# A change to a kernel

A Trainium2 kernel in raw Bass. Each change is traced through the code before it is run; then its result is given, and at the end why.

## The inputs

From the reference program:

~~~python
D_MODEL = 1024
BATCH = 1
SEQ = 512
DEPTH = 2
CHUNK = 64
Q_BLOCK = 128
N_MIXERS = 2
SB_HEADS = 16
SB_HEAD_DIM = D_MODEL // SB_HEADS
DIFF_HEADS = 8
DIFF_HEAD_DIM = D_MODEL // (2 * DIFF_HEADS)
DIFF_V_DIM = 2 * DIFF_HEAD_DIM
ROPE_THETA = 500000.0
ROT_DIM = DIFF_HEAD_DIM // 4
D_FF = -(-8 * D_MODEL // (3 * 256)) * 256
EPS = 1e-6
NEG_INF = -1e30
N_SB = (DEPTH + 1) // 2
N_DIFF = DEPTH // 2
DEPTH_2 = 1
NORM_EPS = 1e-6
POOL_WINDOWS = (2, 4, 8, 16)
POOL_GROUPS = 4
POOL_WIDTH = D_MODEL // 2
POOL_GROUP_DIM = POOL_WIDTH // POOL_GROUPS
ATTN_HEADS = 8
ATTN_HEAD_DIM = 64
ATTN_WIDTH = ATTN_HEADS * ATTN_HEAD_DIM
SSD_HEAD_DIM = 64
SSD_WIDTH = D_MODEL
SSD_HEADS = SSD_WIDTH // SSD_HEAD_DIM
SSD_GROUPS = 2
SSD_STATE = 128
SSD_CONV = 4
SSD_CHUNK = 128
SSD_CONV_CH = SSD_WIDTH + 2 * SSD_GROUPS * SSD_STATE
N_BRANCH = 3
FFN_DIM = 2816
FFN_CONV = 3
IN_TOTAL = sum(IN_SPLITS)
_drawn_inputs = setup_inputs
def setup_inputs(seed=0):
    out = dict(first_inputs(seed))
    for name, value in second_inputs(seed + 1).items():
        if name != "x":
            out[name + "_2"] = value
    return out
def setup_inputs(seed=0):
    import zlib
    import numpy as np
    out = dict(_drawn_inputs(seed))
    spreads = {}
    factors = {'q_norm': 4.804,
     'k_norm': 4.826,
     'lambda_k1': 175.104,
     'lambda_q2': 6.997,
     'lambda_k2': 8.0,
     'sub_norm': 4.884,
     'norm_mix_2': 4.574,
     'ssd_conv_b_2': 6.147,
     'ssd_norm_2': 23.5,
     'norm_ffn_2': 6.045,
     'ffn_conv_b_2': 6.19,
     'norm_final_2': 25.535,
     'lambda_q1': 64.0,
     'ssd_d_2': 64.0,
     'pool_scale_2': 2.715}
    for name, (base, spread) in spreads.items():
        noise = np.random.default_rng([zlib.crc32(name.encode()), seed]).standard_normal(out[name].shape)
        drawn = base * np.exp(spread * noise) if base else spread * noise
        out[name] = jnp.asarray(drawn.astype(out[name].dtype))
    for name, factor in factors.items():
        out[name] = (out[name] * factor).astype(out[name].dtype)
    return out
~~~

## The kernel

This version passes the check below. Parts that the changes do not touch are left out, as marked.

~~~python
import numpy as np
import concourse.bass as bass
from concourse import mybir
from contextlib import ExitStack
P = 128
SEQ = 512
DM = 1024
KT = DM // P
DFF = 2816
FT = DFF // P
NB = SEQ // P
HIDE = -float(2 ** 100)
# ... lines 13 to 18 left out
TABLES = ["ident", "ones", "ones64"]
# ... lines 20 to 23 left out
T_EPS = T_FREQ + 1
# ... lines 25 to 31 left out
X_BC = X_XS + DM
X_DT, X_GATE = 4616, 4632
BC_TILES = (0, 2, 1, 3)
def shape_tables():
    k, q = np.arange(P)[:, None], np.arange(P)[None, :]
    t = {
# ... lines 38 to 46 left out
        "ones64": k // 64 == q // 64,
# ... lines 48 to 66 left out
class At:
    def __init__(self, first, reg=None, step=0):
        self.first, self.reg, self.step = first, reg, step
    def __add__(self, k):
        return At(self.first + k, self.reg, self.step)
    def of(self, times, plus=0):
        k = times * self.first + plus
        return k if self.reg is None else self.reg * (times * self.step) + k
    @property
    def slot(self):
        return self.first % 2
    def half(self):
        return At(self.first // 2, self.reg, self.step // 2)
    def ds(self, size=1):
        return bass.ds(self.of(size), size)
    def ds_from(self, first):
        return bass.ds(self.of(1, first), 1)
    def scale(self, m):
        return At(self.first * m, self.reg, self.step * m)
class Steps:
    def __init__(self, eng, sem, start):
        self.eng, self.sem, self.start, self.n = eng, sem, start, 0
    def did(self, ins):
        ins.then_inc(self.sem, 1)
        self.n += 1
    def settle(self):
        self.eng.wait_ge(self.sem, self.start.of(1, self.n))
# ... lines 94 to 103 left out
def three_blocks(nc, tables, x, positions, attn_norm, w_in, w_out, q_norm, k_norm, lambda_q1, lambda_k1,
# ... lines 105 to 110 left out
    U_QKV, U_WO, U_FF, U_DN = [0, 100], [24, 124], [32, 132, 293], [76, 176, 337]
# ... lines 112 to 119 left out
    with ctx:
        def sem(name):
            return ctx.enter_context(nc.semaphore(name))
# ... lines 123 to 142 left out
        cosT, sinT = fixed("cosT", [P, SEQ]), fixed("sinT", [P, SEQ])
# ... lines 144 to 150 left out
            def new(name, shape, dt=f32):
                t = nc.alloc_sbuf_tensor_at(name, shape, dt, offset=at[0])
                at[0] += 4 * int(np.prod(shape[1:])) + 31 & ~31
                assert at[0] <= nc.sbuf_usable_end, (name, at[0], nc.sbuf_usable_end)
                return t
            return new
        new = place(0)
        x_tok = new("x_tok", [P, NB, DM])
# ... lines 159 to 162 left out
        new = place(0)
        o_hi = new("o_hi", [P, KT, SEQ], f32r)
        o_lo = new("o_lo", [P, KT, SEQ], f32r)
        qb = [new(f"qb{s}", [P, SEQ]) for s in range(2)]
        kb = [new(f"kb{s}", [P, SEQ]) for s in range(2)]
# ... lines 168 to 177 left out
        new = place(mix0)
        q_raw = [new(f"q_raw{j}", [P, SEQ]) for j in range(2)]
        q_sq, q_rs, q_n, q_c = (new(f"q_{k}", [P, SEQ]) for k in ("sq", "rs", "n", "c"))
        cosK, sinK = new("cosK", [P, SEQ]), new("sinK", [P, SEQ])
        prob = [[new(f"prob{s}{m}", [P, SEQ]) for m in range(2)] for s in range(2)]
# ... lines 183 to 188 stand in the diff
        ya_hi, ya_lo = new("ya_hi", [P, 4, SEQ], f32r), new("ya_lo", [P, 4, SEQ], f32r)
        ys_hi, ys_lo = new("ys_hi", [P, KT, SEQ], f32r), new("ys_lo", [P, KT, SEQ], f32r)
        new = place(48 * 1024)
        y_raw = new("y_raw", [P, KT, SEQ])
        new = place(64 * 1024)
        pad = [new(f"pad{s}", [P, 16 + SEQ]) for s in range(3)]
        pdev, pout = new("pdev", [P, SEQ]), new("pout", [P, SEQ])
        new = place(64 * 1024)
# ... lines 197 to 202 left out
        new = place(32 * 1024)
        fprobT = new("fprobT", [P, 2, NB, SEQ])
        new = place(64 * 1024)
# ... lines 206 to 216 left out
        new = place(32 * 1024)
# ... lines 218 to 221 left out
        new = place(91 * 1024)
        fd_z, fd_l = new("fd_z", [48, SEQ]), new("fd_l", [48, SEQ])
        fd_0, fd_c = new("fd_0", [48, SEQ]), new("fd_c", [48, SEQ])
        new = place(103 * 1024)
        grs = [new(f"grs{g}", [P, SEQ]) for g in range(2)]
        new = place(107 * 1024)
        c_fox, c_ssd = new("c_fox", [P, SEQ], f32r), new("c_ssd", [P, SEQ], f32r)
        new = place(109 * 1024)
        w7_hi = [new(f"w7_hi{f}", [P, P], f32r) for f in range(2)]
        w7_lo = [new(f"w7_lo{f}", [P, P], f32r) for f in range(2)]
        new = place(111 * 1024)
        dtT = new("dtT", [P, 2, NB, 16])
        cT = new("cT", [P, NB, 16])
        new = place(64 * 1024)
# ... lines 236 to 238 left out
        new = place(107 * 1024)
        g_sig.append(new("g_sig1", [P, SEQ]))
        m_sum = new("m_sum", [P, SEQ])
        new = place(88 * 1024)
        out_tok = new("out_tok", [P, NB, DM])
        new = place(105 * 1024)
        rs_tok = new("rs_tok", [P, NB])
        new = place(96 * 1024)
        cpad = [new(f"cpad{s}", [P, 2 + SEQ]) for s in range(2)]
        cout = [new(f"cout{s}", [P, SEQ]) for s in range(2)]
        new = place(0)
# ... lines 250 to 256 left out
        S2 = [ctx.enter_context(nc.psum_tensor(f"S{s}", [P, 2, SEQ], f32)) for s in range(2)]
        S = [S2[s // 2][:, s % 2, :] for s in range(4)]
        ob = ctx.enter_context(nc.psum_tensor("ob", [P, SEQ], f32))
        misc = ctx.enter_context(nc.psum_tensor("misc", [P, SEQ], f32))
        second_half = (ob, lin[(V_DN[2] + KT - 2) % 2], lin[(V_DN[2] + KT - 1) % 2], misc)
        def table(name):
            n = TABLES.index(name)
            return tab[:, n * P:(n + 1) * P]
# ... lines 265 to 290 left out
        df_z, df_max, df_p, df_mix = sem("df_z"), sem("df_max"), sem("df_p"), sem("df_mix")
        df_tr, df_copied, df_pv, df_vtr, df_vt = sem("df_tr"), sem("df_copied"), sem("df_pv"), sem("df_vtr"), sem("df_vt")
        df_sq, df_sum, df_rs, df_gain, df_qk = sem("df_sq"), sem("df_sum"), sem("df_rs"), sem("df_gain"), sem("df_qk")
# ... lines 294 to 311 left out
        def out_bank(l, f):
            return {2: (misc, S[0])[l], 3: (S[0], S[1])[l]}.get(f, lin[(V_WO[l] + f) % 2])
# ... lines 314 to 317 left out
        def _(sp):
# ... lines 319 to 322 left out
            def load(u, w, col, kt0=0, kts=KT):
# ... lines 324 to 326 left out
                sp.dma_start(raw[u.slot][:, 0:kts, :], kview(w)[:, kt0:kt0 + kts, bass.ds(col, P)])\
                  .then_inc(raw_in[u.slot], 16)
# ... lines 329 to 350 left out
            load(At(0), w_in[0], 0)
            load(At(1), w_in[0], DM)
# ... lines 353 to 362 left out
            def qkv(layer, pairs, w, u0, cols):
                def one(n, last=None, loaded=0):
                    for j, c in enumerate(cols[loaded:], loaded):
                        load(n.scale(3) + (u0 + j), w, n.of(P, c))
                if u0 == 0:
                    one(At(0), loaded=2)
                    one(At(1))
                by_two(sp, pairs, one, 0 if u0 else 2)
# ... lines 371 to 378 left out
                by_two(sp, FT, one)
            def down(w, u0):
                def one(f, last=None):
                    load(f.scale(3) + u0, w, f.of(P), 0, 8)
                    load(f.scale(3) + (u0 + 1), w, f.of(P), 8, 8)
# ... lines 384 to 390 stand in the diff
            if until == 3:
                w2 = w_in_2[0]
                for g in range(4):
                    load(At(U_POOL + g), w2, P * g)
                u = At(U_FD)
                sp.wait_ge(lo_ready, u.of(1, 1))
                for c, x0, n, s_in in ((0, X_F, 8, fd_in), (32, X_DT, 16, raw_in[u.slot])):
                    sp.dma_start(raw[u.slot][:, :, c:c + n], kview(w2)[:, :, x0:x0 + n]).then_inc(s_in, 16)
                qkv(2, 4, w2, U_FOX, (X_Q, X_Q + 512, X_Q + 1024))
# ... lines 400 to 404 left out
                def merge_tile(f, last=None):
                    for b, (w, kts) in enumerate(((p_pool_2, 4), (p_attn_2, 4), (p_ssd_2, KT))):
                        load(f.scale(6) + (U_MRG + 2 * b), w2, f.of(P, X_GATE + DM * b))
# ... lines 408 to 422 left out
        def _(act):
# ... lines 424 to 426 left out
            def hi(u):
                act.wait_ge(raw_in[u.slot], u.half().of(16, 16))
                act.wait_ge(lin_done, u.of(1, 1))
                act.activation(w_hi[u.slot][:, :, :], raw[u.slot][:, :, :], ACT.Copy).then_inc(hi_ready, 1)
            def squares(v, r):
                act.wait_ge(evac, v.of(1, 1 + CREDIT))
                act.wait_ge(sq_sums, r.of(1, 2))
                act.activation(sq[:, :], xt[r.slot][:, :], ACT.Square).then_inc(sq_ready, 1)
            def token_scale(n, u=None):
# ... lines 436 to 439 left out
                act.activation(rsB[:, :], misc[:, :], ACT.Ln, scale=1.0 / DM, bias=eps_col).then_inc(rs_ready, 1)
                act.wait_ge(rs_ready, 2 * n + 1)
                act.activation(rsB[:, :], rsB[:, :], ACT.Exp, scale=-0.5).then_inc(rs_ready, 1)
            def rotary_and_exps():
                act.wait_ge(prep, PREP_TURN)
                act.activation(sinT[:, :], turn[:, :], ACT.Sin).then_inc(prep_act, 1)
                act.activation(whole[:, :], turn[:, :], ACT.Abs).then_inc(prep_act, 1)
                act.wait_ge(prep_act, 2)
                act.activation(cosT[:, :], whole[:, :], ACT.Sin, scale=-1.0, bias=tab[:, T_HALF_PI:T_HALF_PI + 1])\
# ... lines 449 to 451 left out
                act.activation(lam_sum[:, :], lam_sum[:, :], ACT.Exp).then_inc(prep_act, 1)
                act.activation(cols[32:48, C_A:C_A + 1], cols[32:48, C_A:C_A + 1], ACT.Exp).then_inc(prep_act, 1)
            def stick_breaking(u0):
                def soften(n, g):
# ... lines 456 to 460 left out
                    act.activation(soft_j, soft_j, ACT.Exp, scale=-1.0).then_inc(sb_soft_t, 1)
                    act.wait_ge(sb_soft_t, t.of(3, 2))
                    act.activation(soft_j, soft_j, ACT.Ln, bias=1.0).then_inc(sb_soft_t, 1)
                def weights(n, g):
                    t, j = n.scale(4) + g, NB - 1 - g
                    act.wait_ge(sb_exp_in, t.of(1, 1))
                    act.activation(wgt[:, :, OFF[j]:OFF[j] + SPAN[j]], S2[g % 2][:, :, 0:SPAN[j]], ACT.Exp).then_inc(sb_w, 1)
# ... lines 468 to 491 left out
                by_two(act, KT, pair)
            def differential(u0, v0):
                def exps(n, i):
                    N = P * (i + 1)
# ... lines 496 to 510 stand in the diff
                    act.wait_ge(df_tr, n.of(4, i + 1))
                    act.activation(diffT[:, 0:i + 1, P * i:P * i + P],
                                   misc[:, 0:P * (i + 1)].rearrange("p (j c) -> p j c", c=P), ACT.Copy).then_inc(df_copied, 1)
                def values(n):
                    act.wait_ge(df_vtr, n.of(1, 1))
                    act.activation(vt[n.slot][:, :, :], misc[:, :].rearrange("p (b c) -> p b c", b=NB), ACT.Copy)\
                       .then_inc(df_vt, 1)
                def out_norm(n):
                    act.wait_ge(df_pv, n.of(1, 2))
                    act.activation(o_sq[:, :], ob[:, :], ACT.Square).then_inc(df_osq, 1)
                    act.wait_ge(df_osum, n.of(1, 1))
                    act.activation(o_rs[:, :], S[2][:, :], ACT.Ln, scale=1.0 / P, bias=eps_col).then_inc(df_ors, 1)
                    act.wait_ge(df_ors, n.of(2, 3))
                    act.activation(o_rs[:, :], o_rs[:, :], ACT.Exp, scale=-0.5).then_inc(df_ors, 1)
# ... lines 525 to 551 left out
                        qk_scale(n + 1, 1)
                    out_norm(n)
                    if not last:
                        values(n + 1)
                hi(At(u0 + 2))
# ... lines 557 to 563 stand in the diff
                by_two(act, KT, head)
            def residual_begun(u0, v0, r0):
                def squares_of(f):
                    act.wait_ge(evac, v0 + f + 1 + CREDIT)
                    act.wait_ge(sq_sums, r0 + f + 2)
# ... lines 569 to 596 left out
            def forget_and_dt():
# ... lines 598 to 602 left out
                act.activation(fd_l[:, :], fd_l[:, :], ACT.Exp, scale=-1.0).then_inc(fd_soft, 1)
                act.wait_ge(fd_soft, 2)
                act.activation(fd_l[:, :], fd_l[:, :], ACT.Ln, bias=1.0).then_inc(fd_soft, 1)
                hi(At(U_FOX + 2))
            def decays():
                act.wait_ge(fd_step, FD_SUMS)
                for c in range(NB):
                    act.activation(fd_l[32:48, P * c:P * c + P], fd_c[32:48, P * c:P * c + P], ACT.Exp, scale=-1.0,
                                   bias=fd_c[32:48, P * c + P - 1:P * c + P]).then_inc(fd_dec, 1)
            def forgetting():
                def exps(n, i):
                    N, t = P * (i + 1), 4 * n + i
                    act.wait_ge(fx_max, 2 * t + 2)
                    for a in range(2):
                        act.activation(fprob[i % 2][:, a, 0:N], S2[i % 2][:, a, 0:N], ACT.Exp, bias=fmax[:, i, a:a + 1],
                                       accum_out=fsum[:, i, a:a + 1]).then_inc(fx_p, 1)
# ... lines 619 to 655 left out
            def ssd():
# ... lines 657 to 662 left out
                def group_log(g):
                    act.wait_ge(sd_gs, 4 * g + 4)
                    act.activation(grs[g][:, :], S[3][:, :], ACT.Ln, scale=1.0 / 512, bias=eps_col).then_inc(sd_grs, 1)
                def group_root(g):
                    act.wait_ge(sd_grs, 2 * g + 1)
                    act.activation(grs[g][:, :], grs[g][:, :], ACT.Exp, scale=-0.5).then_inc(sd_grs, 1)
# ... lines 669 to 672 left out
                for n in range(KT):
                    hi(At(U_SSD + 2 * n + 3))
                    for a in range(2):
                        act.wait_ge(sd_dec, 2 * n + a + 1)
                        act.activation(E[a][:, :], S[a][:, :], ACT.Exp).then_inc(sd_E, 1)
                    for a in range(2):
                        for c in range(NB):
                            k = slice(P * c, P * c + P)
                            act.activation(L[a][:, k], S[a][:, k], ACT.Relu, scale=-1.0,
                                           bias=cT[:, c, 2 * n + a:2 * n + a + 1]).then_inc(sd_gap, 1)
                        act.wait_ge(sd_gap, NB * (2 * n + a + 1))
                        act.activation(L[a][:, :], L[a][:, :], ACT.Exp, scale=-1.0).then_inc(sd_L, 1)
# ... lines 685 to 731 left out
            eps_col = tab[:, T_EPS:T_EPS + 1]
# ... lines 733 to 745 left out
            for l in range(min(until, 2)):
                if l == 0:
                    stick_breaking(U_QKV[l])
                else:
                    differential(U_QKV[l], V_QKV[l])
# ... lines 751 to 756 left out
                token_scale(2 * l + 2, None if end else (U_QKV[1], U_POOL)[l])
            if until == 3:
# ... lines 759 to 773 left out
                act.activation(rs_tok[:, :], misc[:, 0:16 * NB:16], ACT.Ln, scale=1.0 / DM, bias=eps_col).then_inc(rs_ready, 1)
                act.wait_ge(rs_ready, 13)
                act.activation(rs_tok[:, :], rs_tok[:, :], ACT.Exp, scale=-0.5).then_inc(rs_ready, 1)
                act.wait_ge(rs_ready, 14)
                for b in range(NB):
                    act.wait_ge(fin_tr, b + 1)
                    act.activation(out_tok[:, b, 0:SEQ], S[b][:, :], ACT.Copy, scale=rs_tok[:, b:b + 1]).then_inc(fin_first, 1)
        @block.vector
        def _(dve):
# ... lines 783 to 791 left out
            def split(u):
                dve.wait_ge(hi_ready, u.of(1, 1))
                dve.tensor_tensor(w_lo[u.slot][:, :, :], raw[u.slot][:, :, :], w_hi[u.slot][:, :, :].bitcast(f32),
# ... lines 795 to 799 left out
            def residual_tile(v, u, f, r, gain, last):
                dve.wait_ge(sq_ready, r.of(1, 1))
                leave(v, u)
                residual_sum(lin[v.slot], f, r)
                residual_rest(v, f, r, gain, last)
            def residual_sum(acc, f, r):
                dve.tensor_tensor(xt[r.slot][:, :], acc[:, :], xT[:, f.ds(), :], ALU.add).then_inc(evac, 1)
            def residual_rest(v, f, r, gain, last):
                x_f = xT[:, f.ds(), :]
                g = vec[:, f.ds_from(gain)]
                s = Steps(dve, resid, r.scale(3))
                dve.wait_ge(evac, v.of(1, LIN0))
                s.did(dve.tensor_scalar(x_f, xt[r.slot][:, :], 1.0, None, ALU.mult))
                s.did(dve.tensor_scalar(h_hi[:, f.ds(), :], xt[r.slot][:, :], g, None, ALU.mult))
                s.settle()
                s.did(dve.scalar_tensor_tensor(h_lo[:, f.ds(), :], xt[r.slot][:, :], g, h_hi[:, f.ds(), :].bitcast(f32),
                                               ALU.mult, ALU.subtract))
                if not last:
                    dve.wait_ge(sq_ready, r.of(1, 1 + CREDIT))
                    dve.wait_ge(sq_sums, r.of(1, 2))
                    dve.tensor_tensor(sq_sum[:, :], sq_sum[:, :], sq[:, :], ALU.add).then_inc(sq_sums, 1)
# ... lines 821 to 835 left out
            def residual_begun(l, gain):
# ... lines 837 to 840 left out
                def take(f):
# ... lines 842 to 845 left out
                    dve.tensor_tensor(xT[:, f, :], out_bank(l, f)[:, :], xT[:, f, :], ALU.add).then_inc(evac, 1)
                def rest(f):
# ... lines 848 to 854 left out
                    if f < KT - 1:
                        dve.wait_ge(sq_ready, r + 1 + CREDIT)
                        dve.wait_ge(sq_sums, r + 2)
                        dve.tensor_tensor(sq_sum[:, :], sq_sum[:, :], sq[:, :], ALU.add).then_inc(sq_sums, 1)
# ... lines 859 to 875 left out
            def stick_breaking(u0, v0):
                def qkv_tile(n, j):
                    v = n.scale(3) + (v0 + j)
                    leave(v, n.scale(3) + (u0 + j))
                    dst = (qb[n.slot], kb[n.slot], vf)[j]
                    dve.scalar_tensor_tensor(dst[:, :], lin[v.slot][:, :], 0.125 if j == 0 else 1.0, rsB[:, :],
                                             ALU.mult, ALU.mult).then_inc(evac, 1)
                def values(n):
                    dve.wait_ge(sb_vtr, n.of(1, 1))
                    dve.tensor_copy(vt[n.slot][:, :, :], misc[:, :].rearrange("p (b c) -> p b c", b=NB))\
                       .then_inc(sb_vt, 1)
                def softplus(n, g):
                    j = NB - 1 - g
                    N, blk = SPAN[j], slice(OFF[j], OFF[j] + SPAN[j])
                    s = Steps(dve, sb_soft, n.scale(SB_SOFT[NB]) + SB_SOFT[g])
                    dve.wait_ge(sb_soft_t, (n.scale(4) + g).of(3, 3))
                    s.did(dve.scalar_tensor_tensor(soft[:, :, blk], S2[g % 2][:, :, 0:N], 0.0, soft_t[:, :, blk], ALU.max, ALU.add))
                    s.settle()
                    if g:
                        later = slice(OFF[j] + P, OFF[j] + N)
                        s.did(dve.tensor_tensor(soft[:, :, later], soft[:, :, later],
                                                soft[:, :, OFF[j + 1]:OFF[j + 1] + SPAN[j + 1]], ALU.add))
# ... lines 898 to 901 left out
                def output(n):
                    s = Steps(dve, sb_o, n.scale(2) + 1)
                    dve.wait_ge(sb_pv, n.of(1, 1))
                    s.did(dve.tensor_scalar(o_hi[:, n.ds(), :], ob[:, :], 1.0, None, ALU.mult))
                    s.settle()
                    s.did(dve.tensor_tensor(o_lo[:, n.ds(), :], ob[:, :], o_hi[:, n.ds(), :].bitcast(f32), ALU.subtract))
# ... lines 908 to 936 left out
                dve.tensor_copy(vec[:, 16:R_ALL], ob[:, 16:R_ALL]).then_inc(vec_ready, 1)
# ... lines 938 to 943 left out
                by_two(dve, KT, pair)
            def differential(u0, v0):
                def maxima(n, i):
                    s = Steps(dve, df_max, n.scale(12) + 3 * i)
                    dve.wait_ge(df_z, n.of(4, i + 1))
# ... lines 949 to 955 stand in the diff
                    dve.wait_ge(df_p, n.of(8, 2 * i + 2))
                    s.did(dve.reciprocal(dinv[:, c, :], dsum[:, c, :]))
                    s.settle()
                    s.did(dve.tensor_scalar(dinv[:, c, 1:2], dinv[:, c, 1:2], cols[:, C_NLAM:C_NLAM + 1], None, ALU.mult))
                    s.settle()
                    s.did(dve.tensor_scalar(prob[c][1][:, 0:N], prob[c][1][:, 0:N], dinv[:, c, 1:2], None, ALU.mult))
                    s.settle()
                    s.did(dve.scalar_tensor_tensor(diff[c][:, 0:N], prob[c][0][:, 0:N], dinv[:, c, 0:1], prob[c][1][:, 0:N],
                                                   ALU.mult, ALU.add))
                def qkv_tile(n, j):
                    v = n.scale(3) + (v0 + j)
                    leave(v, n.scale(3) + (u0 + j))
# ... lines 968 to 990 stand in the diff
                    s.did(dve.scalar_tensor_tensor(o_n[:, :], ob[:, :], cols[:, C_SUB:C_SUB + 1], o_rs[:, :], ALU.mult, ALU.mult))
                    s.settle()
                    s.did(dve.tensor_scalar(o_hi[:, n.ds(), :], o_n[:, :], 1.0, None, ALU.mult))
                    s.settle()
                    s.did(dve.tensor_tensor(o_lo[:, n.ds(), :], o_n[:, :], o_hi[:, n.ds(), :].bitcast(f32), ALU.subtract))
                def head(n, last):
# ... lines 997 to 1012 left out
                    if last:
                        keep_row(1, 1)
                    split(At(U_WO[1] + 2) if last else u + 2)
                    mix(n, 3)
# ... lines 1017 to 1028 stand in the diff
                for dst, c in ((cosK, C_KG), (sinK, C_KS), (cosT, C_QG), (sinT, C_QS)):
                    turned.did(dve.tensor_scalar(dst[:, :], (cosT, sinT)[c in (C_KS, C_QS)][:, :], cols[:, c:c + 1], None, ALU.mult))
                    if c == C_KS:
                        turned.settle()
                qkv_tile(At(0), 0)
                turned.settle()
                split(At(u0 + 2))
# ... lines 1036 to 1047 stand in the diff
                    s = Steps(dve, ff_step, f.scale(3) + 3 * FT * layer)
                    v, u = f.scale(2) + v0, f.scale(2) + u0
                    leave(v, u)
                    dve.tensor_tensor(gate[:, :], lin[v.slot][:, :], rsB[:, :], ALU.mult).then_inc(evac, 1)
                    split(u + 2)
                    leave(v + 1, u + 1)
                    dve.tensor_tensor(up[:, :], lin[(v + 1).slot][:, :], rsB[:, :], ALU.mult).then_inc(evac, 1)
# ... lines 1055 to 1063 left out
            def pooling():
# ... lines 1065 to 1067 left out
                steps = Steps(dve, pl_step, At(0))
                def mixed(g):
                    dve.wait_ge(pl_mix, g + 1)
                    steps.settle()
                    steps.did(dve.tensor_scalar(pout[:, :], ob[:, :], vec[:, R_PSCALE + g:R_PSCALE + g + 1], None, ALU.mult))
# ... lines 1073 to 1076 left out
                for g, w in enumerate(POOL_WINDOWS):
# ... lines 1078 to 1080 left out
                    dve.tensor_tensor(pad[0][:, 16:], lin[v.slot][:, :], rsB[:, :], ALU.mult).then_inc(evac, 1)
                    dve.wait_ge(evac, v.of(1, LIN0))
                    src, k = 0, 1
                    while k < w:
                        dst = 1 if src != 1 else 2
                        steps.did(dve.tensor_tensor(pad[dst][:, 16:], pad[src][:, 16:], pad[src][:, 16 - k:16 + SEQ - k], ALU.add))
# ... lines 1087 to 1097 left out
            def fox_tile(n, j):
# ... lines 1099 to 1101 left out
                dve.scalar_tensor_tensor(dst[:, :], lin[v.slot][:, :], 0.125 if j == 0 else 1.0, rsB[:, :],
                                         ALU.mult, ALU.mult).then_inc(evac, 1)
            fd_steps = Steps(dve, fd_step, At(0))
            def forget_and_dt(last_mix):
# ... lines 1106 to 1111 left out
                dve.tensor_tensor(fd_z[:, :], lin[v.slot][0:48, :], rsB[0:48, :], ALU.mult).then_inc(evac, 1)
                dve.wait_ge(evac, v.of(1, LIN0))
                for r in (slice(0, 8), slice(32, 48)):
                    s.did(dve.tensor_scalar(fd_z[r, :], fd_z[r, :], cols[r, C_FDB:C_FDB + 1], None, ALU.add))
# ... lines 1116 to 1123 left out
                s.did(dve.tensor_tensor_scan(fd_c[0:8, :], fd_l[0:8, :], fd_0[0:8, :], 0.0, ALU.add, ALU.add))
# ... lines 1125 to 1130 left out
            def dt_sums():
                s, r = fd_steps, slice(32, 48)
                s.did(dve.scalar_tensor_tensor(fd_z[r, :], fd_z[r, :], 0.0, fd_l[r, :], ALU.max, ALU.add))
# ... lines 1134 to 1136 left out
                for c in range(NB):
                    k = slice(P * c, P * c + P)
                    s.did(dve.tensor_tensor_scan(fd_c[r, k], fd_l[r, k], fd_0[r, k], 0.0, ALU.add, ALU.add))
# ... lines 1140 to 1197 left out
            def fox_output(n):
                dve.wait_ge(fx_pv, n + 1)
                dve.tensor_copy(ya_hi[:, n, :], ob[:, :]).then_inc(fx_o, 1)
                dve.wait_ge(fx_o, 2 * n + 1)
                dve.tensor_tensor(ya_lo[:, n, :], ob[:, :], ya_hi[:, n, :].bitcast(f32), ALU.subtract).then_inc(fx_o, 1)
            def causal_conv(t, v, u, done):
                leave(v, u)
                s = Steps(dve, cv_step, At(4 * done))
# ... lines 1206 to 1208 left out
                dve.tensor_tensor(convB[:, 3:], lin[v.slot][:, :], rsB[:, :], ALU.mult).then_inc(evac, 1)
                dve.wait_ge(evac, v.of(1, LIN0))
                w = [vec[:, R_SCW + 12 * k + t:R_SCW + 12 * k + t + 1] for k in range(4)]
                s.did(dve.tensor_scalar(conv[:, :], convB[:, 3:], w[3], vec[:, R_SCB + t:R_SCB + t + 1], ALU.mult, ALU.add))
                for k in range(3):
                    s.settle()
                    s.did(dve.scalar_tensor_tensor(conv[:, :], convB[:, k:k + SEQ], w[k], conv[:, :], ALU.mult, ALU.add))
            def bc_tiles():
# ... lines 1217 to 1224 left out
                for g in range(2):
# ... lines 1226 to 1232 left out
                    dve.tensor_tensor(CB[g][:, :].rearrange("p (c l) -> p c l", c=NB),
                                      S[0][:, :].rearrange("p (c l) -> p c l", c=NB),
# ... lines 1235 to 1238 left out
            def ssd():
                def x_tile(n):
                    causal_conv(n, At(V_SSD + 2 * n), At(U_SSD + 2 * n), 4 + n)
                def z_tile(n):
# ... lines 1243 to 1245 left out
                    dve.tensor_tensor(z_raw[:, :], lin[v.slot][:, :], rsB[:, :], ALU.mult).then_inc(evac, 1)
# ... lines 1247 to 1253 left out
                def states(n):
                    s = Steps(dve, sd_h, At(5 * n))
                    dve.wait_ge(sd_st, n + 1)
                    s.did(dve.tensor_copy(state[:, 0, :], S[2][:, 0:P]))
                    for c in (1, 2):
                        s.settle()
                        for a in range(2):
                            k = slice(64 * a, 64 * a + 64)
                            s.did(dve.scalar_tensor_tensor(state[:, c, k], state[:, c - 1, k], E[a][:, P * c + P - 1:P * c + P],
                                                           S[2][:, P * c + 64 * a:P * c + 64 * a + 64], ALU.mult, ALU.add))
# ... lines 1264 to 1311 left out
            def merge():
                def begin():
# ... lines 1314 to 1328 left out
                    def gate_of(b):
                        v = v0 + 2 * b
                        leave(v, u0 + 2 * b)
                        dve.tensor_tensor(g_raw[b % 2][:, :], lin[v.slot][:, :], rsB[:, :], ALU.mult).then_inc(evac, 1)
# ... lines 1333 to 1360 left out
                def one(f, last):
                    s = Steps(dve, mg_step, f.scale(4) + 1)
                    v0, u0 = f.scale(6) + V_MRG, f.scale(6) + U_MRG
                    for b in range(3):
                        v = v0 + 2 * b
                        leave(v, u0 + 2 * b)
                        dve.tensor_tensor(g_raw[b % 2][:, :], lin[v.slot][:, :], rsB[:, :], ALU.mult).then_inc(evac, 1)
# ... lines 1368 to 1373 left out
                        dve.tensor_tensor(dst[:, :], lin[(v + 1).slot][:, :], g_sig[b % 2][:, :], ALU.mult).then_inc(evac, 1)
# ... lines 1375 to 1385 left out
            def conv_swiglu(u0, v0):
# ... lines 1387 to 1389 left out
                def one(f, last):
                    for j in range(2):
# ... lines 1392 to 1394 left out
                        dve.tensor_tensor(cpad[j][:, 2:], lin[v.slot][:, :], rsB[:, :], ALU.mult).then_inc(evac, 1)
# ... lines 1396 to 1411 left out
            def last_residual():
                dve.wait_ge(ss_done, R_DN[2] // KT - 1)
                dve.memset(sq_sum[:, :], 0.0).then_inc(sq_sums, 1)
                for f in range(KT):
# ... lines 1416 to 1421 left out
                    dve.tensor_tensor(xt[r.slot][:, :], lin[v.slot][:, :], xT[:, f, :], ALU.add).then_inc(evac, 1)
# ... lines 1423 to 1425 left out
                    if f < KT - 1:
                        dve.wait_ge(sq_ready, r.of(1, 1 + CREDIT))
                        dve.wait_ge(sq_sums, r.of(1, 2))
                        dve.tensor_tensor(sq_sum[:, :], sq_sum[:, :], sq[:, :], ALU.add).then_inc(sq_sums, 1)
# ... lines 1430 to 1486 left out
            for f in range(KT):
                dve.wait_ge(x_tr, f + 1)
                dve.tensor_copy(xT[:, f, :], S[f % 4][:, :]).then_inc(x_kept, 1)
                if f == 0:
                    dve.wait_ge(vec_tr, 1)
                    dve.tensor_copy(vec[:, 0:16], ob[:, 0:16]).then_inc(vec_ready, 1)
# ... lines 1493 to 1495 left out
            for l in range(min(until, 2)):
                if l:
                    dve.wait_ge(rs_ready, 4 * l + 2)
                (stick_breaking, differential)[l](U_QKV[l], V_QKV[l])
# ... lines 1500 to 1517 left out
        def _(pe):
            pe.sem_inc(lin_done, CREDIT)
            pe.sem_inc(df_pv, 1)
            def product(u, v, hi, lo, k0=0, kts=KT, first=True, last=True, parts=(0, 1, 2), ks=None, late=None, free=None):
                acc, wh, wl = lin[v.slot][:, :], w_hi[u.slot], w_lo[u.slot]
# ... lines 1523 to 1537 left out
            def sum_squares(r0):
                pe.wait_ge(sq_sums, r0 + KT + 1)
                pe.matmul(misc[:, :], table("ones"), sq_sum[:, :], start=True, stop=False)
                pe.wait_ge(sq_ready, r0 + KT + CREDIT)
                pe.matmul(misc[:, :], table("ones"), sq[:, :], start=False, stop=True).then_inc(ss_done, 1)
            def begin_out(l, f, parts, rows=range(KT - 1)):
                u, acc = At(U_WO[l] + f), out_bank(l, f)
                wh, wl = w_hi[u.slot], w_lo[u.slot]
# ... lines 1546 to 1580 left out
            def stick_breaking(u0, v0, late):
                def scores(n, g):
# ... lines 1583 to 1585 left out
                    for a in range(2):
                        k = slice(64 * a, 64 * a + 64)
                        pe.matmul(S2[g % 2][:, a, 0:SPAN[j]], kb[n.slot][k, P * j:P * j + P], qb[n.slot][k, P * j:SEQ],
# ... lines 1589 to 1607 left out
                def weigh(n, g):
# ... lines 1609 to 1613 left out
                    for a in range(2):
                        cols = slice(64 * a, 64 * a + 64)
                        ins = pe.matmul(ob[cols, P * j:SEQ], vt[n.slot][:, j, cols], wgt[:, a, OFF[j]:OFF[j] + SPAN[j]],
# ... lines 1617 to 1619 left out
                def turn_values(n):
                    pe.wait_ge(evac, n.of(3, v0 + 3 + CREDIT))
                    pe.wait_ge(sb_vt, n.of(1))
                    for b in range(NB):
                        ins = pe.transpose(misc[:, b * P:(b + 1) * P], vf[:, b * P:(b + 1) * P], table("ident"))
# ... lines 1625 to 1683 left out
            def differential(u0, v0, late):
                def scores(n, i):
                    N = P * (i + 1)
                    if i >= 2:
                        pe.wait_ge(df_p, n.of(8, 2 * (i - 1)))
                    for m in range(2):
                        rows_, dst = slice(64 * m, 64 * m + 64), S[2 * (i % 2) + m]
                        pe.matmul(dst[:, 0:N], qb[n.slot][rows_, P * i:P * i + P], kb[n.slot][rows_, 0:N], start=True, stop=True)
                    for m in range(2):
                        rows_ = slice(64 * m, 64 * m + 64)
                        ins = pe.matmul(S[2 * (i % 2) + m][:, N - 64:N], mask("hide_diff")[rows_, :],
# ... lines 1695 to 1697 left out
                def turn_diff(n, i):
                    pe.wait_ge(df_mix, n.of(16, 4 * i + 4))
                    if i:
                        pe.wait_ge(df_copied, n.of(4, i))
                    for j in range(i + 1):
                        ins = pe.transpose(misc[:, P * j:P * j + P], diff[i % 2][:, P * j:P * j + P], table("ident"))
                    ins.then_inc(df_tr, 1)
                def qk_sum(n, j, ahead=True):
# ... lines 1706 to 1712 stand in the diff
                        pe.wait_ge(df_rs, n.of(4, 5))
                    pe.wait_ge(df_vt, n.of(1, 1))
                    for j in range(NB):
                        ins = pe.matmul(ob[:, P * j:SEQ], vt[n.slot][:, j, :], diffT[:, j, P * j:SEQ], start=j == 0, stop=j == NB - 1)
                    ins.then_inc(df_pv, 1)
                def turn_values(n, v_at):
                    pe.wait_ge(evac, v_at)
                    for b in range(NB):
                        ins = pe.transpose(misc[:, b * P:(b + 1) * P], vf[:, b * P:(b + 1) * P], table("ident"))
                    ins.then_inc(df_vtr, 1)
                def out_sum(n):
                    pe.wait_ge(df_osq, n.of(1, 1))
                    pe.wait_ge(df_p, n.of(8, 8))
                    pe.matmul(S[2][:, :], table("ones"), o_sq[:, :], start=True, stop=True).then_inc(df_osum, 1)
# ... lines 1727 to 1733 stand in the diff
                    if not last:
                        linear(n + 1, 0)
                    else:
                        pe.wait_ge(df_o, n.of(3))
                        begin_out(1, 0, (0, 1, 2), range(KT - 2))
# ... lines 1739 to 1754 left out
                    if last:
                        pe.wait_ge(df_p, n.of(8, 6))
# ... lines 1757 to 1805 left out
            def pooling(late):
                def mix(g):
                    pe.wait_ge(pl_step, pooled(g))
                    pe.matmul(ob[:, :], pmix[:, g, :], pdev[:, :], start=True, stop=True).then_inc(pl_mix, 1)
# ... lines 1810 to 1817 left out
            def forgetting(last_mix):
                def linear(n, j, parts=(0, 1, 2)):
                    product(At(U_FOX + 3 * n + j), At(V_FOX + 3 * n + j), h_hi, h_lo, parts=parts)
                def turn_values(n):
# ... lines 1822 to 1824 left out
                    for b in range(NB):
                        ins = pe.transpose(misc[:, b * P:(b + 1) * P], fv[:, b * P:(b + 1) * P], table("ident"))
# ... lines 1827 to 1842 left out
                def turn(n, i):
                    pe.wait_ge(fx_n, 3 * (4 * n + i) + 3)
                    for a in range(2):
                        for j in range(i + 1):
                            ins = pe.transpose(S2[i % 2][:, a, P * j:P * j + P], fprob[i % 2][:, a, P * j:P * j + P], table("ident"))
                    ins.then_inc(fx_tr, 1)
                def weigh(n):
# ... lines 1850 to 1853 left out
                    for j in range(NB):
                        for a in range(2):
                            k = slice(64 * a, 64 * a + 64)
                            ins = pe.matmul(ob[k, P * j:SEQ], fvt[n % 2][:, j, k], fprobT[:, a, j, P * j:SEQ], start=j == 0,
# ... lines 1858 to 1863 left out
                def turn_decays():
                    pe.wait_ge(fd_step, FD_ALL)
                    for k, src in enumerate((fd_z, fd_l, fd_c)):
                        for c in range(NB):
                            ins = pe.transpose(misc[:, 64 * k + 16 * c:64 * k + 16 * c + 16], src[32:48, P * c:P * c + P],
                                               table("ident")[32:48, 32:48])
# ... lines 1870 to 1896 left out
            def bc_tiles():
                def group(g):
                    pe.wait_ge(cv_silu, 2 * g + 2)
                    pe.wait_ge(bc_kept, 2 * g)
                    for b in range(NB):
                        ins = pe.transpose(misc[:, b * P:(b + 1) * P], Bf[:, b * P:(b + 1) * P], table("ident"))
                    ins.then_inc(bc_tr, 1)
                    for c in range(NB):
                        k = slice(P * c, P * c + P)
                        ins = pe.matmul(S[0][:, k], Bf[:, k], CT[g][:, k], start=True, stop=True)
# ... lines 1907 to 1912 left out
            def group_sum(n):
# ... lines 1914 to 1916 left out
                pe.matmul(S[3][:, :], table("ones"), y_sq[:, :], start=n % 4 == 0, stop=n % 4 == 3).then_inc(sd_gs, 1)
            def ssd():
                def turn_x(n):
                    pe.wait_ge(cv_silu, 4 + n + 1)
                    for b in range(NB):
                        ins = pe.transpose(misc[:, b * P:(b + 1) * P], xs[n % 2][:, b * P:(b + 1) * P], table("ident"))
# ... lines 1923 to 1925 left out
                for n in range(KT):
                    g = n // 4
                    for a in range(2):
                        r, e = slice(64 * a, 64 * a + 64), 2 * n + a
                        pick = table_r("pick")[r, e:e + 1]
                        pe.matmul(S[a][:, :], pick.to_broadcast([64, P]), c_ssd[r, :], start=True, stop=True).then_inc(sd_dec, 1)
                    product(At(U_SSD + 2 * n + 2), At(V_SSD + 2 * n + 2), h_hi, h_lo, parts=(0,))
                    pe.wait_ge(sd_xd, 2 * n + 2)
                    for c in range(3):
                        ins = pe.matmul(S[2][:, P * c:P * c + P], Bt[g][:, c, :], xdd[n % 2][:, c, :], start=True, stop=True)
# ... lines 1936 to 1948 left out
                    for c in range(NB):
                        t = slice(P * c, P * c + P)
                        for a in range(2):
                            k = slice(64 * a, 64 * a + 64)
                            ins = pe.matmul(ob[k, t], xd[n % 2][:, c, k], L[a][:, t], start=True, stop=c == 0)
# ... lines 1954 to 2000 left out
            def x_squares(f):
                pe.wait_ge(sq_ready, f + 1 + CREDIT)
                pe.matmul(misc[:, :], table("ones"), (sq, sq_sum)[f % 2][:, :], start=f == 0, stop=f == KT - 1).then_inc(x_sq, 1)
            pe.wait_ge(tab_in, 32)
            pe.transpose(ob[:, 0:16], rows[0][0:16, :], table("ident")[0:16, 0:16]).then_inc(vec_tr, 1)
# ... lines 2006 to 2015 left out
            def turn_vectors():
                pe.wait_ge(rows_in, 16 * ROWS_IN)
                pe.wait_ge(vec_ready, 1)
                for n, m in enumerate((P, P, 51)):
                    pe.transpose(ob[:, n * P:n * P + m], rows[n][0:m, :], table("ident")[0:m, 0:m]).then_inc(vec_tr, 1)
# ... lines 2021 to 2084 left out
~~~

## The check

Each version is built for the chip and then run in the instruction-level simulator with its race detector on. The run must end, and the outputs must be finite and agree with the reference within bounds. A version can fail by a data race, a semaphore race, a deadlock, NaN or inf, wrong values, a read of memory that it has not written, or a refusal by the build. The simulator fills memory that was never written with NaN and refuses most reads of bytes that still belong to an earlier tile.

## Change 1, to the kernel above

~~~diff
--- before.py
+++ after.py
@@ -183,6 +183,7 @@
         diff = [new(f"diff{s}", [P, SEQ]) for s in range(2)]
         diffT = new("diffT", [P, NB, SEQ])
         dmax, dsum, dinv = (new(f"d{k}", [P, 2, 2]) for k in ("max", "sum", "inv"))
+        q_inv = [new(f"q_inv{s}", [P, NB, 2]) for s in range(2)]
         o_sq, o_rs, o_n = (new(f"o_{k}", [P, SEQ]) for k in ("sq", "rs", "n"))
         new = place(0)
         yp_hi, yp_lo = new("yp_hi", [P, 4, SEQ], f32r), new("yp_lo", [P, 4, SEQ], f32r)
@@ -384,7 +385,7 @@
                     load(f.scale(3) + (u0 + 2), w, f.of(P), 16, 6)
                 by_two(sp, KT, one)
             for l in range(min(until, 2)):
-                qkv(l, KT, w_in[l], U_QKV[l], (0, DM, 2 * DM))
+                qkv(l, KT, w_in[l], U_QKV[l], ((0, DM, 2 * DM), (DM, 0, 2 * DM))[l])
                 tiles(KT, w_out[l], U_WO[l])
                 gate_up(w_gate[l], 0, w_up[l], 0, U_FF[l])
                 down(w_down[l], U_DN[l])
@@ -496,15 +497,17 @@
                     act.wait_ge(df_max, n.of(12, 3 * i + 3))
                     for m in range(2):
                         act.activation(prob[i % 2][m][:, 0:N], S[2 * (i % 2) + m][:, 0:N], ACT.Exp,
-                                       bias=dmax[:, i % 2, m:m + 1], accum_out=dsum[:, i % 2, m:m + 1]).then_inc(df_p, 1)
+                                       bias=dmax[:, i % 2, m:m + 1], scale=q_inv[n.slot][:, i, m:m + 1], accum_out=dsum[:, i % 2, m:m + 1]).then_inc(df_p, 1)
                 def qk_square(n, j):
                     act.wait_ge(evac, n.of(3, v0 + j + 1 + CREDIT))
                     act.activation(q_sq[:, :], q_raw[j][:, :], ACT.Square).then_inc(df_sq, 1)
                 def qk_scale(n, j):
+                    rs = q_inv[n.slot][:, :, :] if j else q_rs[:, :]
+                    sums = S[0][:, 0:2 * NB].rearrange("p (b m) -> p b m", m=2) if j else ob[:, :]
                     act.wait_ge(df_sum, n.of(2, j + 1))
-                    act.activation(q_rs[:, :], (ob, S[0])[j][:, :], ACT.Ln, scale=1.0 / 64, bias=eps_col).then_inc(df_rs, 1)
+                    act.activation(rs, sums, ACT.Ln, scale=1.0 / 64, bias=eps_col).then_inc(df_rs, 1)
                     act.wait_ge(df_rs, n.of(4, 2 * j + 1))
-                    act.activation(q_rs[:, :], q_rs[:, :], ACT.Exp, scale=-0.5).then_inc(df_rs, 1)
+                    act.activation(rs, rs, ACT.Exp, scale=-0.5).then_inc(df_rs, 1)
                 def keep_turned(n, i):
                     if i == 0:
                         act.wait_ge(df_pv, n.of(1, 1))
@@ -557,7 +560,6 @@
                 qk_square(At(0), 0)
                 qk_scale(At(0), 0)
                 qk_square(At(0), 1)
-                act.wait_ge(df_qk, 5)
                 qk_scale(At(0), 1)
                 hi(At(u0 + 3))
                 values(At(0))
@@ -949,7 +951,10 @@
                     for m in range(2):
                         s.did(dve.tensor_reduce(dmax[:, i % 2, m:m + 1], S[2 * (i % 2) + m][:, 0:P * (i + 1)], AX.X, ALU.max))
                     s.settle()
-                    s.did(dve.tensor_scalar(dmax[:, i % 2, :], dmax[:, i % 2, :], -1.0, None, ALU.mult))
+                    if i == 0:
+                        dve.wait_ge(df_rs, n.of(4, 4))
+                    s.did(dve.scalar_tensor_tensor(dmax[:, i % 2, :], dmax[:, i % 2, :], -1.0, q_inv[n.slot][:, i, :], ALU.mult,
+                                                   ALU.mult))
                 def mix(n, i):
                     N, c = P * (i + 1), i % 2
                     s = Steps(dve, df_mix, n.scale(16) + 4 * i)
@@ -968,23 +973,23 @@
                     dst = (q_raw[0], q_raw[1], vf)[j]
                     dve.tensor_tensor(dst[:, :], lin[v.slot][:, :], rsB[:, :], ALU.mult).then_inc(evac, 1)
                 def qk_parts(n, j, begun=True):
-                    s = Steps(dve, df_qk, n.scale(10) + 5 * j)
+                    s = Steps(dve, df_qk, n.scale(9) + 5 * j)
                     dve.wait_ge(evac, (n.scale(3) + (v0 + j)).of(1, LIN0))
                     if begun:
                         s.settle()
-                    s.did(dve.tensor_tensor(q_n[:, :], q_raw[j][:, :], (cosT, cosK)[j][:, :], ALU.mult))
+                    s.did(dve.tensor_tensor(q_n[:, :], q_raw[j][:, :], (cosK, cosT)[j][:, :], ALU.mult))
                     s.did(dve.stream_shuffle(q_c[:, :], q_raw[j][:, :], SWAP))
                 def qk_turn(n, j):
-                    s = Steps(dve, df_qk, n.scale(10) + (5 * j + 2))
-                    s.settle()
-                    s.did(dve.tensor_tensor(q_c[:, :], q_c[:, :], (sinT, sinK)[j][:, :], ALU.mult))
-                    s.settle()
-                    s.did(dve.tensor_tensor(q_n[:, :], q_n[:, :], q_c[:, :], ALU.add))
-                def qk_scaled(n, j):
-                    s = Steps(dve, df_qk, n.scale(10) + (5 * j + 4))
-                    s.settle()
-                    dve.wait_ge(df_rs, n.of(4, 2 * j + 2))
-                    s.did(dve.tensor_tensor((qb, kb)[j][n.slot][:, :], q_n[:, :], q_rs[:, :], ALU.mult))
+                    s = Steps(dve, df_qk, n.scale(9) + (5 * j + 2))
+                    s.settle()
+                    s.did(dve.tensor_tensor(q_c[:, :], q_c[:, :], (sinK, sinT)[j][:, :], ALU.mult))
+                    s.settle()
+                    s.did(dve.tensor_tensor((q_n, qb[n.slot])[j][:, :], q_n[:, :], q_c[:, :], ALU.add))
+                def key_scaled(n):
+                    s = Steps(dve, df_qk, n.scale(9) + 4)
+                    s.settle()
+                    dve.wait_ge(df_rs, n.of(4, 2))
+                    s.did(dve.tensor_tensor(kb[n.slot][:, :], q_n[:, :], q_rs[:, :], ALU.mult))
                 def output(n):
                     s = Steps(dve, df_o, n.scale(3) + 3)
                     dve.wait_ge(df_ors, n.of(2, 4))
@@ -1017,12 +1022,11 @@
                     if last:
                         split(At(U_WO[1] + 3))
                     if not last:
-                        qk_scaled(n + 1, 0)
+                        key_scaled(n + 1)
                         qkv_tile(n + 1, 1)
                         qk_parts(n + 1, 1)
                         qk_turn(n + 1, 1)
                         split(u + 3)
-                        qk_scaled(n + 1, 1)
                         qkv_tile(n + 1, 2)
                     output(n)
                 turned = Steps(dve, df_gain, At(0))
@@ -1036,12 +1040,11 @@
                 qk_parts(At(0), 0, False)
                 qk_turn(At(0), 0)
                 qkv_tile(At(0), 1)
-                qk_scaled(At(0), 0)
+                key_scaled(At(0))
                 qk_parts(At(0), 1)
                 qk_turn(At(0), 1)
                 qkv_tile(At(0), 2)
                 split(At(u0 + 3))
-                qk_scaled(At(0), 1)
                 by_two(dve, KT, head)
             def swiglu(layer, u0, v0):
                 def one(f, last):
@@ -1706,7 +1709,13 @@
                     pe.wait_ge(df_sq, n.of(2, j + 1))
                     if j and ahead:
                         pe.wait_ge(df_p, n.of(8, -2))
-                    pe.matmul((ob, S[0])[j][:, :], table("ones64"), q_sq[:, :], start=True, stop=True).then_inc(df_sum, 1)
+                    if j == 0:
+                        pe.matmul(ob[:, :], table("ones64"), q_sq[:, :], start=True, stop=True).then_inc(df_sum, 1)
+                        return
+                    for b in range(NB):
+                        ins = pe.matmul(S[0][:, 2 * b:2 * b + 2], q_sq[:, P * b:P * b + P], table("ones64")[:, 0:P:64], start=True,
+                                        stop=True)
+                    ins.then_inc(df_sum, 1)
                 def weigh(n, last):
                     pe.wait_ge(df_copied, n.of(4, 4))
                     if not last:
@@ -1727,7 +1736,7 @@
                 def linear(n, j, parts=(0, 1, 2), late=None):
                     product(n.scale(3) + (u0 + j), n.scale(3) + (v0 + j), h_hi, h_lo, parts=parts, late=late)
                 def head(n, last):
-                    pe.wait_ge(df_qk, n.of(10, 10))
+                    pe.wait_ge(df_qk, n.of(9, 9))
                     scores(n, 0)
                     pe.wait_ge(df_ors, n.of(2, 1))
                     scores(n, 1)
~~~

### Trace

1. The diff, hunk by hunk.
 - SBUF: two `q_inv` buffers [P, 4, 2], before `o_sq`.
 - SP: layer 1 loads columns `(DM, 0, 2*DM)`, so tile 0 is the key and tile 1 the query.
 - ACT `exps`: adds `scale=q_inv[n.slot][:, i, m:m+1]`. `qk_scale` with j=1 reads `S[0][:, 0:8]` and writes `q_inv`.
 - ACT prologue: `act.wait_ge(df_qk, 5)` goes.
 - DVE `maxima`: multiplies by `q_inv` after a `df_rs` wait when i is 0.
 - DVE `qk_parts`, `qk_turn`, `key_scaled`: 9 counts of `df_qk` per head instead of 10; the turned query goes straight to `qb`.
 - DVE head and prologue: both `qk_scaled(.., 1)` calls go.
 - PE `qk_sum`: j=1 becomes four [P, 2] matmuls into bank `S[0]`.
 - PE head: waits for `df_qk` at `n.of(9, 9)`.

2. Key and query swap. `one` loads offset DM first in layer 1; the special `loaded=2` path belongs to u0 == 0. `(cosK, cosT)[j]` and `(sinK, sinT)[j]` follow the swap. `key_scaled` writes `kb`, and j=1 writes `qb`. `scores` uses `qb` as stationary and `kb` as moving operand, so output partitions are query tokens. The roles agree.

3. The new sum. For b=0 the stationary operand is `q_sq[:, 0:128]` and the moving one `table("ones64")[:, 0:P:64]`, columns 0 and 64. Column 0 is one on rows 0 to 63, column 64 on rows 64 to 127. The output is token by head-half, at `S[0][:, 0:2]`; b=3 writes 6:8. The view `"p (b m) -> p b m"` gives [P, 4, 2], as `q_inv` has. Do the repeated `start=True` matmuls harm earlier columns? The Trainium skill's page "PSUM — Partial Sum Buffer" says that such a flag clears bits, not data, and none of the four accumulates later. The values stand.

4. The arithmetic. The old query was (turned query)·rs; rs depends only on token and half, so scaling raw scores by `q_inv[:, i, m]` in the exponent is equal. `q_inv` is an Exp result, thus positive, so the raw maximum stays the maximum and the bias is `-max * q_inv`. The mask is -2^100 times a modest factor, finite in fp32. Bias, scale and accumulator are per-partition fp32 operands of an ACTIVATE. Values are right if every access is ordered.

5. `df_qk` counts. Head 0: parts 1, 2; turn 3, 4; key 5; parts 6, 7; turn 8, 9. Head 1 has base 9: parts 10, 11; turn 12, 13; key 14; then 15 to 18. The last head, n=7, ends at 72, and PE waits `9*7+9 = 72`. `qk_parts(n, 1)` settles at base+5, so `key_scaled` has read `q_n` before it is rewritten. No printed wait still counts in tens.

6. The removed ACT wait. It kept `q_rs` from being overwritten by the second scale before the first product read it. The second scale now writes `q_inv`, so that need is gone. In the steady loop, `qkv_tile(n+1, 1)` follows `key_scaled(n+1)`. This one closes.

7. `q_inv` itself. Exp raises `df_rs` to 4n+4. `maxima(n, 0)` waits for exactly that on DVE; ACT waits for `df_max` at 12n+3, which follows it, before its first scaled exponential. Reuse at n+2 comes after all of `exps(n, i)` and hence after the maxima. Ordered both ways.

8. `q_raw[1]` lost one guard: the old `qk_scaled(n, 1)` put the Square before the next write. `maxima(n, 0)` now takes `df_rs >= 4n+4`, before `qkv_tile(n+1, 1)` in the head. That covers the Square as well.

9. Bank `S[0]`. ACT reads it in the Ln of `qk_scale(n, 1)`; PE overwrites it in `scores(n, 0)`. Before the change, `df_qk >= 10n+10` contained `qk_scaled(n, 1)`, which had waited for `df_rs >= 4n+4`; that put the Ln before the scores. Now count 9n+9 comes from `qk_turn(n, 1)`, which waits only on `df_qk` itself, and the preceding `key_scaled` waits for `df_rs >= 4n+2`. Is the read still ordered by another path?

10. Middle trip, n=1. `scores(1, 0)` stands directly before `pe.wait_ge(df_ors, n.of(2, 1))`, which needs the Ln of `out_norm(0)`; that Ln needs `out_sum(0)`, so PE must have issued `out_sum(0)` before `scores(1, 0)`. `out_sum(0)` waits `df_osq >= 1`, from the Square in `out_norm(0)`, after `qk_scale(1, 1)` on ACT. Inside `qk_scale(1, 1)`, ACT waits `df_rs >= 4+3`, the Ln's own completion, before going on. So the read is ordered for n=1, and likewise for n=7.

11. First trip, n=0. There is no earlier `out_norm`. ACT runs `qk_square(0, 1)`, `qk_scale(0, 1)`, `hi(u0+3)`, `values(0)`. PE waits `df_sq >= 2` for the sum and later `df_qk >= 9` for `scores(0, 0)`. `linear(0, 2)` uses unit u0+2, whose `hi` came before `qk_square(0, 0)`. `turn_values(0)` waits on `evac`. DVE reaches count 9 through `evac`, `lin_done`, `hi_ready`, `df_rs >= 2` and its own counts. None of these needs `df_rs` at 3 or 4. `weigh` waits `df_vt` only after the scores, and `maxima(0, 0)` waits `df_rs >= 4` only once the scores exist. Thus Ln on `S[0][:, 0:8]` and the matmul writing `S[0][:, 0:128]` have no printed order. The rest of PE's prologue is left out; the old code needed no such wait there.

12. The hazard in step 11 is a PSUM one as well: the skill's PSUM page says a ScalarE read and a TensorE write on one bank and quadrant collide. If scores win, `q_inv` also takes wrong sums.

13. Deadlock check. `maxima(0, 0)` needs `df_rs` 4, which ACT gives before any `df_max` wait. Space grows by 64 bytes; the total cannot be formed.

14. Forecast: values, counts and later heads hold. The likely first failure is the unordered pair on bank `S[0]` in head 0, a data race that a detector of orderings reports even if timing is kind; only an unprinted prologue wait would close it.

Verdict before the run: it fails with a data race (chance of passing: 30 in 100).

### Result

The version failed with a data race.

~~~text
PsumBankConflict: PSUM bank conflict (core 0): PE WRITE(S0) and the earlier Activation READ(S0) both use PSUM bank 2, partitions 0-31, and nothing orders them: the earlier instruction is Activation instruction #301 and engine PE is only synchronized with Activation instructions through #300.
Prior Instruction I-1572 : ACT Activation wait:S[df_sum]>=2 out=[dt.float32@q_inv0_115_set:[[8, 128], [1, 8]]] in=[dt.float32@S0_set:[[1024, 128], [1, 8]], dt.float32@tab_58_set+449:[[452, 128], [1, 1]], 0.015625, 0] func=ActivationFunctionType.Ln  update:S[df_rs]++1
Current Instruction I-8179 :  PE Matmult wait:S[df_qk]>=R[PE_tmp_8176] out=[dt.float32@S0_set:[[1024, 128], [1, 128]]] in=[dt.float32@kb0_87_set:[[512, 64], [1, 128]], dt.float32@qb0_85_set:[[512, 64], [1, 128]]] start_tensor_calc=True stop_tensor_calc=True tile_size=(64, 128) tile_position=(0, 0) 
~~~

## Trying a fix

Step 11 found it: the Activation READ is the first trip's `Ln` on bank `S[0]`, synchronized one instruction short (#300 against #301); the PE WRITE is `scores(0, 0)` behind its `df_qk` wait. PE must also wait for that `Ln`, the third `df_rs` count of each head.

~~~diff
--- before.py
+++ after.py
@@ -1738,4 +1738,5 @@
                 def head(n, last):
                     pe.wait_ge(df_qk, n.of(9, 9))
+                    pe.wait_ge(df_rs, n.of(4, 3))
                     scores(n, 0)
                     pe.wait_ge(df_ors, n.of(2, 1))
~~~

Count 4n+3 of `df_rs` is raised by the `Ln` itself, so every `scores(n, 0)` now follows the read. The next increment, from `Exp`, waits for that same count, so no semaphore race arises. ACT needs only `df_sum` at 2n+2, likely issued by PE before the head, so no deadlock is expected. Other `S[0]` reuses keep their `df_p` waits. The remaining risk is space or an order in left-out lines. Chance of passing: 88 in 100.

The patched version passed the check.

The pass confirms that the added `df_rs` wait orders the read before `scores(n, 0)`, and that neither a deadlock nor a space overrun followed; the patched version was not run on a chip. It cures the fault and keeps the whole change. "ACT needs only `df_sum`" holds for the `Ln`'s own wait: `qk_square` before it also waits on `evac`. That PE issues the sum before the head was a guess at left-out lines.

## Why change 1 failed

Formerly the last `df_qk` count of a head came from `qk_scaled(n, 1)`, which had waited for `df_rs` at 4n+4, so that count implied a finished Ln.

The rule comes from the message and the Trainium skill's PSUM page: a ScalarE read and a TensorE write on one bank and quadrant must be ordered by semaphores, since they collide if they run at the same time, and the read can then return wrong data. On hardware the results could be wrong whenever the two overlap. No chip run is shown.

The trace in hindsight. The forecast before the run was right. Step 11 decided it: at n=0 nothing printed brings `df_rs` 3 to PE before `scores(0, 0)`. Step 9 found the lost guard, 4n+4 reduced to 4n+2. Step 10 recounted the later heads: `df_rs` 7, waited for on ACT before the Square of `out_norm(0)`, and `df_osq` 1, on which `out_sum(0)` waits, order n=1; the `df_ors` 3 wait stands after `scores(1, 0)` and only shows that `out_sum(0)` was issued earlier. Step 11 left one doubt, a possible wait in the unprinted PE prologue; the message settles it, since PE is ordered only through #300. The patched version settles that the check accepts the swapped query and key, the nine counts and the narrow sums of steps 2 to 5.

To carry over. When a change removes the instruction that waited on one semaphore before raising another, check every consumer of the second count for each access, such as this PSUM read, that the count used to put before it, and test the first trip apart from the steady loop.
